# A change to a kernel

A Trainium2 kernel in raw Bass. Each change is traced through the code before it is run; then its result is given, and at the end why.

## The inputs

From the reference program:

~~~python
D_MODEL = 1024
BATCH = 1
SEQ = 256
DEPTH = 1
RG_WIDTH = 1024
RG_BLOCKS = 4
RG_BLOCK_DIM = RG_WIDTH // RG_BLOCKS
RG_CONV = 4
RG_C = 8.0
GDN_QK_HEADS = 8
GDN_V_HEADS = 16
GDN_DK = 128
GDN_DV = 128
GDN_KEY_DIM = GDN_QK_HEADS * GDN_DK
GDN_VAL_DIM = GDN_V_HEADS * GDN_DV
GDN_CONV = 4
GDN_CHUNK = 64
N_EXPERTS = 32
TOP_K = 4
D_EXPERT = 1024
SWIGLU_ALPHA = 1.702
SWIGLU_LIMIT = 7.0
MOE_BLOCK = 128
EPS = 1e-6
IN_SIZES = (RG_WIDTH, RG_WIDTH,
            GDN_KEY_DIM, GDN_KEY_DIM, GDN_VAL_DIM,
            GDN_VAL_DIM,
            GDN_V_HEADS, GDN_V_HEADS,
            D_MODEL, D_MODEL)
D_IN = 2 * RG_WIDTH + 2 * GDN_KEY_DIM + 2 * GDN_VAL_DIM + 2 * GDN_V_HEADS + 2 * D_MODEL
kernel_name = "hybrid_rglru_gdn_moe_block"
~~~

The reference program's inputs, by name, type and shape:

~~~text
x: float32 [1, 256, 1024]
norm_mix_w: float32 [1, 1024]
w_in: float32 [1, 1024, 10272]
rg_conv_w: float32 [1, 4, 1024]
rg_conv_b: float32 [1, 1024]
rg_gate_a_w: float32 [1, 4, 256, 256]
rg_gate_a_b: float32 [1, 4, 256]
rg_gate_x_w: float32 [1, 4, 256, 256]
rg_gate_x_b: float32 [1, 4, 256]
rg_lambda: float32 [1, 1024]
gdn_conv_w: float32 [1, 4, 4096]
gdn_A_log: float32 [1, 16]
gdn_dt_bias: float32 [1, 16]
gdn_norm_w: float32 [1, 128]
w_branch_rg: float32 [1, 1024, 1024]
w_branch_gdn: float32 [1, 2048, 1024]
w_out: float32 [1, 1024, 1024]
norm_ffn_w: float32 [1, 1024]
router_w: float32 [1, 1024, 32]
router_b: float32 [1, 32]
moe_w_gate_up: float32 [1, 32, 1024, 2048]
moe_b_gate_up: float32 [1, 32, 2048]
moe_w_down: float32 [1, 32, 1024, 1024]
moe_b_down: float32 [1, 32, 1024]
norm_final_w: float32 [1024]
~~~

## The kernel

This version passes the check below. Parts that the changes do not touch are left out, as marked.

~~~python
from contextlib import ExitStack
import numpy as np
import concourse.bass as bass
from concourse import mybir
F32 = mybir.dt.float32
I32 = mybir.dt.int32
ALU = mybir.AluOpType
ACT = mybir.ActivationFunctionType
AX = mybir.AxisListType.X
P = 128
D = 1024
T = 256
NT = T // P
KT = D // P
RGB = 4
RG_C = 8.0
QKH = 8
VH = 16
DK = 128
LEVELS = 7
NE = 32
TOP = 4
CAP = 64
FT = 8
LIMIT = 7.0
ALPHA = 1.702
EPS = 1e-6
BIG = 1e30
SLOT = 2048
NSLOT = 12
GELU_C = 0.7978845608028654
GELU_A = 0.044715
VEC = {}
_n = 0
for _name, _w in (("norm_mix", KT), ("rg_cw", 4 * KT), ("rg_cb", KT), ("ba", KT), ("bx", KT), ("lam", KT),
                  ("gdn_cw", QKH * 4 * 4), ("gdn_norm", 1), ("b_gu", NE * 2 * FT)):
    VEC[_name] = (_n, _w)
    _n += _w
NVEC = _n
ROW = {"router_b": (0, NE), "dt_bias": (32, VH), "A_log": (48, VH)}
NROW = 64
CON = {}
# ... lines 43 to 45 left out
    CON[_name] = (_n, _w)
    _n += _w
NCON = _n
def constants():
    s, c = np.arange(P)[:, None], np.arange(P)[None, :]
    con = np.zeros((P, NCON), np.float32)
    def put(name, v):
        o, w = CON[name]
        con[:, o:o + w] = v
    put("ident", s == c)
    put("tri_incl", s <= c)
    put("tri_strict", s < c)
    put("ones", 1.0)
    put("neg", np.where(c < s, -BIG, 0.0))
    masks = []
    for level in range(LEVELS):
        b = 2 ** level
        masks.append((s // (2 * b) == c // (2 * b)) & (s % (2 * b) < b) & (c % (2 * b) >= b))
    put("masks", np.concatenate(masks, axis=1))
    eye = (s == c).astype(np.float32)
    put("ident_qk", np.concatenate([0.5 * eye] * 2 + [0.5 * DK ** -0.5 * eye] * 2, axis=1))
    put("ident_half", 0.5 * eye)
    put("slots", np.tile(np.arange(CAP), 2)[None, :])
    return con
class Steps:
    def __init__(self, sem, names, rounds=1, lacking=(), before=0):
        self.sem, self.names, self.rounds, self.before = sem, names, rounds, before
        self.short = [n for n in names if n not in lacking]
        self.at = 0
    def _list(self, r):
        return self.short if isinstance(r, int) and r == self.rounds - 1 else self.names
    def ends(self, name, r=0):
        names = self._list(r)
        self.at %= len(names)
        assert names[self.at] == name, (name, names[self.at])
        self.at += 1
        return self.sem, 1
    def past(self, name, r=0):
        return self.sem, self.before + r * len(self.names) + self._list(r).index(name) + 1
def build(nc, x, vec, row, con, w_rg, w_rgg, w_ba, w_gdn, w_gates, w_bg, w_br, w_out, ffn_rows,
          moe_gu, moe_down, b_down, out):
    ctx = ExitStack()
    with ctx:
        def sb(name, shape, dt=F32):
            return ctx.enter_context(nc.sbuf_tensor(name, shape, dt))
        def sem(name):
            return ctx.enter_context(nc.semaphore(name))
        ring = sb("ring", [P, NSLOT, SLOT])
        h = sb("h", [P, NT, D])
        xnT = sb("xnT", [P, KT, T])
        mixT = sb("mixT", [P, KT, T])
        rgo = sb("rgo", [P, KT, T])
        og = sb("og", [P, VH, T])
        V = sb("V", [P, NVEC])
        R = sb("R", [P, NROW])
        C = sb("C", [P, NCON])
# ... lines 102 to 104 left out
        cqk = sb("cqk", [P, 2, T])
        cv = sb("cv", [P, 2, T])
        thq = sb("thq", [P, 2, T])
        thv = sb("thv", [P, 2, T])
        zraw = sb("zraw", [P, 2, T])
        zs = sb("zs", [P, 2, T])
        QK = sb("QK", [P, NT, 2, P])
        kt0 = sb("kt0", [P, P])
        attT = sb("attT", [P, NT, 2, P])
        MT = sb("MT", [P, NT, 2, P])
        MM = sb("MM", [P, 3, 4, P])
        XU = sb("XU", [P, 4, 2, P])
        vn = sb("vn", [P, NT, 2, P])
        vk = sb("vk", [P, 2, P])
        S1 = sb("S1", [P, 2, P])
# ... lines 120 to 142 left out
        PS = ctx.enter_context(nc.psum_tensor("PS", [P, 8, 512], F32))
        def vcol(name, i, n=1):
            o, _ = VEC[name]
            return V[:, bass.ds(o + i, n)]
        def con_(name, a=0, n=P):
            o, _ = CON[name]
            return C[:, o + a:o + a + n]
        ident, tri_incl, tri_strict = con_("ident"), con_("tri_incl"), con_("tri_strict")
        ones, neg = con_("ones"), con_("neg")
        def mask(level):
            return con_("masks", level * P)
        def bank(i):
            return PS[:, i, :]
        def bank3(i, a):
            return PS[:, i, :].rearrange("p (a n) -> p a n", a=a)
        def mid(ap, n):
            return ap.unsqueeze(1).broadcast_to([ap.shape[0], n, ap.shape[1]])
        def last(ap, n):
            return ap.unsqueeze(2).broadcast_to([ap.shape[0], ap.shape[1], n])
        x_loaded, con_loaded = sem("x_loaded"), sem("con_loaded")
        vec_loaded, row_loaded, ba_loaded = sem("vec_loaded"), sem("row_loaded"), sem("ba_loaded")
        loaded = [sem(f"loaded{s}") for s in range(NSLOT)]
        used = [sem(f"used{s}") for s in range(NSLOT)]
        rows_loaded, bdown_loaded, stored = sem("rows_loaded"), sem("bdown_loaded"), sem("stored")
        A_act = Steps(sem("a_act"), ["ss0", "ss1"])
        A_pool = Steps(sem("a_pool"), ["rstd"])
        A_dve = Steps(sem("a_dve"), ["pow", "ms", "pad", "xn0", "xn1", "ev0", "ev1", "ev2", "ev3"])
        A_pe = Steps(sem("a_pe"), ["tr0", "tr1", "tr2", "tr3"])
        SP_DVE = ["in_ba", "in_lam", "abs", "y2", "s_rec", "s", "s2",
# ... lines 172 to 197 left out
        Z_dve = Steps(sem("z_dve"), ["ss_o", "diag_o", "og"])
# ... lines 199 to 207 left out
                                     "exs", "sum", "rec", "gate0", "gate1", "pos1", "posm", "cmax",
                                     "c64", "c128", "c192", "csum", "csum2", "loops",
                                     "b0", "b1", "b2", "b3"])
        E_pe = Steps(sem("e_pe"), ["trS", "gather", "scatter"], before=1)
        E_pe0 = Steps(E_pe.sem, ["gather"])
        E_act = Steps(sem("e_act"), ["ST"] + [f"th{f}" for f in range(FT)] + ["xg", "Y"], before=1)
        E_act0 = Steps(E_act.sem, ["xg"])
        E_sel = ["S0", "S1", "SG0", "SG1", "next"]
        E_dve = Steps(sem("e_dve"), [s for f in range(FT) for s in (f"g{f}", f"u{f}", f"u1{f}", f"p{f}", f"hid{f}")]
                      + E_sel + ["y0", "y1", "y2", "y3"], before=len(E_sel))
        E_dve0 = Steps(E_dve.sem, E_sel)
        F_act = Steps(sem("f_act"), ["ss0", "ss1"])
        F_pool = Steps(sem("f_pool"), ["rstd"])
        F_dve = Steps(sem("f_dve"), ["ms", "o0", "o1"])
        S_RG, S_GDN, S_MIX, S_OUT = (0, 1, 2), (3, 4, 5), (6, 7, 8), (9, 10, 11, 0)
        fills = [0] * NSLOT
# ... lines 224 to 226 left out
        ring4 = ring[:, :, :].rearrange("p s (t k c) -> p s t k c", t=2, k=KT)
# ... lines 228 to 234 left out
        def r32(i):
            return rsc[:, 64 * i:64 * i + 64].rearrange("p (n e) -> p n e", n=NT)
# ... lines 237 to 243 left out
        hn = rgo[:, :, :].rearrange("p k t -> p (k t)").rearrange("p (n d) -> p n d", n=NT)
        rows = mixT[:, :, :].rearrange("p k t -> p (k t)").rearrange("p (n d) -> p n d", n=NT)
        ogf = og[:, :, :].rearrange("p k t -> p (k t)")
        gT, bdn = ogf[0:NE, 2816:2816 + T], ogf[0:NE, 3072:3072 + D]
        xg = ogf[:, 0:512].rearrange("p (k s) -> p k s", k=KT)
        hid = ogf[:, 512:1024].rearrange("p (k s) -> p k s", k=FT)
        Y = ogf[:, 1024:1536]
        ST = ogf[:, 1536:1792].rearrange("p (n t) -> p n t", n=NT)
        Ssel = ogf[:, 1792:1920].rearrange("p (n s) -> p n s", n=NT)
        SG = ogf[:, 1920:2176].rearrange("p (n s) -> p n s", n=NT)
        eg_, eu, eu1, ep, eth = (ogf[:, 2176 + 128 * i:2304 + 128 * i].rearrange("p (f s) -> p f s", f=2)
                                 for i in range(5))
        block = ctx.enter_context(nc.Block())
        @block.sync
        def _(sp):
            def fill(slot, n, src, width=SLOT):
                sp.wait_ge(used[slot], n - 1)
                sp.dma_start(ring[:, slot, 0:width], src).then_inc(loaded[slot], 16)
            sp.dma_start(h[:, :, :], x.rearrange("(n p) d -> p n d", p=P)).then_inc(x_loaded, 16)
            sp.dma_start(C[:, :], con).then_inc(con_loaded, 16)
            with sp.Fori(0, RGB) as i:
                fill(S_RG[0], i + 1, w_rg[bass.ds(i, 1), 0].rearrange("a p n -> (a p) n"))
                fill(S_RG[1], i + 1, w_rg[bass.ds(i, 1), 1].rearrange("a p n -> (a p) n"))
                fill(S_RG[2], i + 1, w_rgg[bass.ds(i, 1)].rearrange("a p n -> (a p) n"), D)
            with sp.Fori(0, QKH) as g:
                for j in range(3):
                    fill(S_GDN[j], g + 1, w_gdn[bass.ds(g, 1), j].rearrange("a p n -> (a p) n"))
            w_out_v = w_out.rearrange("(i k p) n -> i p k n", k=2, p=P)
            def fill_out(i):
                s = S_OUT[i]
                sp.wait_ge(used[s], fills[s] - 1)
                sp.dma_start(ring2[:, s, :, :], w_out_v[i]).then_inc(loaded[s], 16)
            for i in range(4):
                fill_out(i)
            def fill_mix(j):
                fill(S_MIX[0], j + 1, w_gates[bass.ds(j, 1)].rearrange("a p n -> (a p) n"))
                fill(S_MIX[1], j + 1, w_bg[bass.ds(j, 1)].rearrange("a p n -> (a p) n"))
                fill(S_MIX[2], j + 1, w_br[bass.ds(j, 1)].rearrange("a p n -> (a p) n"), D)
            fill_mix(0)
            def fill_expert(s, it, e):
                sp.wait_ge(used[s], fills[s] + it)
                if s < FT:
                    src = moe_gu[bass.ds(e, 1), s].rearrange("a p n -> (a p) n")
                    sp.dma_start(ring[:, s, :], src).then_inc(loaded[s], 16)
                else:
                    src = moe_down[bass.ds(e, 1)].rearrange("a (i k p) n -> (a i) p k n", k=2, p=P)[s - FT]
                    sp.dma_start(ring2[:, s, :, :], src).then_inc(loaded[s], 16)
            for s in (1, 2, 3, 4, 5):
                fill_expert(s, 0, 0)
            with sp.Fori(1, KT) as j:
                fill_mix(j)
            for s in (6, 7, 8, 9, 10, 11, 0):
                fill_expert(s, 0, 0)
            sp.wait_ge(*O_dve.past("loops"))
            n_it = sp.value_load(loops[0:1, 0:1], min_val=NE, max_val=4 * NE)
            with sp.Fori(1, n_it) as it:
                for s in range(NSLOT):
                    fill_expert(s, it, it % NE)
        @block.tensor
        def _(pe):
            mm, tr = nc.tensor.matmul, nc.tensor.transpose
            def transposes(src, steps, ready, evacuated, first):
                for b in range(4):
                    if b == 0:
                        pe.wait_ge(*ready)
                    for i in range(4):
                        k, n = 2 * b + i // 2, i % 2
                        ins = tr(PS[:, first + b, i * P:(i + 1) * P], src[:, n, k * P:(k + 1) * P], ident)
                    ins.then_inc(*steps.ends(f"tr{b}"))
# ... lines 313 to 328 left out
            def pair(bank_, slot, a=0, b=2 * KT):
                for i in range(a, b):
                    t, k = i // KT, i % KT
                    ins = mm(PS[:, bank_, t * T:(t + 1) * T], ring4[:, slot, t, k, :], xnT[:, k, :],
                             start=(k == 0), stop=(k == KT - 1))
                return ins
# ... lines 335 to 350 left out
            def load_wait(j, r):
                pe.wait_ge(loaded[S_GDN[j]], 16 * (r + 1))
# ... lines 353 to 360 left out
            def norm_sums(dst, src, r, steps, name):
                for i in range(4):
                    ins = mm(PS[:, TL, dst + i:dst + i + 1], src[:, i // 2, (i % 2) * P:(i % 2 + 1) * P], ones[:, 0:1],
                             start=True, stop=True)
                ins.then_inc(*steps.ends(name, r))
            def gdn_head(g, final):
                def z(a, b):
                    if final:
                        return
                    if a == 0:
                        load_wait(2, g + 1)
                        pe.wait_ge(qk_copied, g + 2)
                    ins = pair(PJ0, S_GDN[2], a, b)
                    if b == 2 * KT:
                        ins.then_inc(used[S_GDN[2]], 1)
# ... lines 376 to 500 left out
            mm(PS[:, 5, 2 * NE:3 * NE], ones, sel_[:, 0, :], start=True, stop=False)
            mm(PS[:, 5, 2 * NE:3 * NE], ones, sel_[:, 1, :], start=False, stop=True).then_inc(*O_pe.ends("pos"))
            pe.wait_ge(*O_dve.past("gate1"))
            for n in range(NT):
# ... lines 505 to 510 left out
                    ins = mm(PS[:, 2 * n + f, :], gT[:, n * P:(n + 1) * P], bdn[:, f * 512:(f + 1) * 512],
                             start=True, stop=True)
            ins.then_inc(*O_pe.ends("bd"))
            GU, XG, DN, SC = 0, 2, 3, 4
            def gather(steps, sel_done):
                pe.wait_ge(*sel_done)
                for k in range(KT):
                    for n in range(NT):
                        ins = mm(PS[:, XG, k * CAP:(k + 1) * CAP], hn[:, n, k * P:(k + 1) * P], Ssel[:, n, :],
                                 start=(n == 0), stop=(n == NT - 1))
                ins.then_inc(*steps.ends("gather"))
            pe.wait_ge(*O_dve.past("b3"))
            n_it = pe.value_load(loops[0:1, 0:1], min_val=NE, max_val=4 * NE)
            gather(E_pe0, E_dve0.past("SG1"))
            with pe.Fori(0, n_it) as it:
                pe.wait_ge(E_dve.sem, E_dve.before + it * len(E_dve.names))
                for n in range(NT):
                    ins = tr(PS[:, SC, n * P:(n + 1) * P], SG[:, n, :], ident)
                ins.then_inc(*E_pe.ends("trS"))
                pe.wait_ge(E_act.sem, E_act.before + it * len(E_act.names))
                for f in range(FT):
                    pe.wait_ge(loaded[f], 16 * (fills[f] + 1) + 16 * it)
                    if f >= 2:
                        pe.wait_ge(*E_dve.past(f"u{f - 2}", it))
                    for t in range(2):
                        for k in range(KT):
                            ins = mm(PS[:, GU + f % 2, t * CAP:(t + 1) * CAP],
                                     ring4[:, f, t, k, :], xg[:, k, :], start=(k == 0), stop=(k == KT - 1))
                    ins.then_inc(used[f], 1)
                gather(E_pe, E_dve.past("SG1", it))
                for f in range(FT):
                    s = FT + f // 2
                    if f % 2 == 0:
                        pe.wait_ge(loaded[s], 16 * (fills[s] + 1) + 16 * it)
                    pe.wait_ge(*E_dve.past(f"hid{f}", it))
                    for half in range(2):
                        ins = mm(PS[half * CAP:(half + 1) * CAP, DN, :], hid[:, f, :],
                                 ring2[:, s, f % 2, half * 512:(half + 1) * 512], start=(f == 0), stop=(f == FT - 1))
                    if f % 2:
                        ins.then_inc(used[s], 1)
                pe.wait_ge(*E_act.past("Y", it))
                for n in range(NT):
                    for half in range(2):
                        ins = mm(PS[:, SC + 2 * n + half, :], ST[half * CAP:(half + 1) * CAP, n, :],
                                 Y[half * CAP:(half + 1) * CAP, :], start=True, stop=True)
                ins.then_inc(*E_pe.ends("scatter"))
        @block.scalar
        def _(act):
            A = nc.scalar.activation
# ... lines 560 to 562 left out
            act.dma_start(W_r[:, :, :], w_ba[1]).then_inc(ba_loaded, 16)
            def flat(ap):
                return ap.rearrange("p a n -> p (a n)")
            def squares(src, steps):
                for n in range(NT):
                    A(flat(hn)[:, n * D:(n + 1) * D], src[:, n, :], ACT.Square,
                      accum_out=ss[:, 2, n:n + 1]).then_inc(*steps.ends(f"ss{n}"))
            act.wait_ge(x_loaded, 16)
            squares(h, A_act)
            act.wait_ge(*B_pe.past("ba"))
            A(tb.rearrange("p (n e) -> p n e", n=NT), PS[:, 4, 0:64].rearrange("p (n e) -> p n e", n=NT)[:, :, 0:VH],
              ACT.Tanh, scale=0.5).then_inc(*B_act.ends("tanh_b"))
            act.wait_ge(*B_dve.past("abs"))
            A(spy, spa, ACT.Exp, scale=-1.0).then_inc(*B_act.ends("exp_abs"))
# ... lines 577 to 613 left out
            def gdn_head(g, final):
# ... lines 615 to 643 left out
                if not final:
                    act.wait_ge(used[S_GDN[2]], g + 2)
                    act.wait_ge(*G_dve.past("s_z", g))
                    A(zraw[:, :, :], bank3(0, 2), ACT.Copy).then_inc(z_copied, 1)
            with act.Fori(0, QKH - 1) as g:
                gdn_head(g, False)
            gdn_head(QKH - 1, True)
            with act.Fori(0, KT) as j:
                act.wait_ge(used[S_MIX[0]], j + 1)
                act.wait_ge(M_dve.sem, j * len(M_dve.names))
                A(thq[:, :, :], bank3(0, 2), ACT.Tanh, scale=0.5).then_inc(*M_act.ends("tanh"))
            act.wait_ge(used[S_OUT[3]], fills[S_OUT[3]])
            act.dma_start(rows, ffn_rows).then_inc(rows_loaded, 16)
            act.dma_start(bdn[:, :], b_down).then_inc(bdown_loaded, 16)
            act.wait_ge(*O_dve.past("h3"))
            squares(h, O_act)
            act.wait_ge(*O_dve.past("negm"))
            for n in range(NT):
                A(exs[:, n, :], logits[:, n, :], ACT.Exp, bias=negm[:, n:n + 1]).then_inc(*O_act.ends(f"exp{n}"))
            act.wait_ge(*O_pe.past("trg"))
            A(gT[:, :], PS[0:NE, 6, 0:T], ACT.Copy).then_inc(*O_act.ends("gT"))
            act.wait_ge(*O_dve.past("loops"))
            n_it = act.value_load(loops[0:1, 0:1], min_val=NE, max_val=4 * NE)
            def copy_gathered(steps):
                A(flat(xg), bank(2), ACT.Copy).then_inc(*steps.ends("xg"))
            act.wait_ge(*E_pe0.past("gather"))
            copy_gathered(E_act0)
            with act.Fori(0, n_it) as it:
                act.wait_ge(*E_pe.past("trS", it))
                A(flat(ST), PS[:, 4, 0:T], ACT.Copy).then_inc(*E_act.ends("ST"))
                for f in range(FT):
                    act.wait_ge(*E_dve.past(f"g{f}", it))
                    A(eth[:, f % 2, 0:CAP], eg_[:, f % 2, 0:CAP], ACT.Tanh, scale=0.5 * ALPHA)\
                        .then_inc(*E_act.ends(f"th{f}"))
                act.wait_ge(*E_pe.past("gather", it))
                copy_gathered(E_act)
                act.wait_ge(used[NSLOT - 1], fills[NSLOT - 1] + 1 + it)
                A(Y, bank(3), ACT.Copy, scale=0.5).then_inc(*E_act.ends("Y"))
            act.wait_ge(E_dve.sem, E_dve.before + n_it * len(E_dve.names))
            squares(h, F_act)
        @block.vector
        def _(dve):
            v = nc.vector
            def convolution(src, dst, tap, bias, steps, names, r):
                if bias is None:
                    ins = v.tensor_scalar(dst, src[:, 3:3 + T], tap(3), None, ALU.mult)
                else:
                    ins = v.tensor_scalar(dst, src[:, 3:3 + T], tap(3), bias, ALU.mult, ALU.add)
                ins.then_inc(*steps.ends(names[0], r))
                for j in range(3):
                    dve.wait_ge(*steps.past(names[j], r))
                    v.scalar_tensor_tensor(dst, src[:, j:j + T], tap(j), dst, ALU.mult, ALU.add)\
                        .then_inc(*steps.ends(names[j + 1], r))
            v.memset(half_pow[:, :], -0.5).then_inc(*A_dve.ends("pow"))
            dve.wait_ge(*A_act.past("ss1"))
# ... lines 699 to 709 left out
            B = B_dve
# ... lines 711 to 720 left out
            v.tensor_scalar(spp, spy, 2.0, None, ALU.add).then_inc(*B.ends("y2"))
# ... lines 722 to 760 left out
            with dve.Fori(0, RGB) as i:
                S = C_dve
# ... lines 763 to 782 left out
                v.scalar_tensor_tensor(m_i, m_i, 1.0, ta[:, :, :], ALU.add, ALU.mult).then_inc(*S.ends("mult"))
# ... lines 784 to 788 left out
            S = Ct_dve
# ... lines 790 to 802 left out
            def out_norm(steps, pe_steps, pool_steps, g, r):
                dve.wait_ge(*pe_steps.past("ss_o", r))
                v.tensor_scalar(ss[:, 0, :], PS[:, 7, 4:8], 1.0 / DK, EPS, ALU.mult, ALU.add)\
                    .then_inc(*steps.ends("ss_o", r))
                dve.wait_ge(*pool_steps.past("r_o", r))
                v.tensor_tensor(diag[:, :, :], mid(con_("ident_half"), 4), last(ss[:, 1, :], P), ALU.mult)\
                    .then_inc(*steps.ends("diag_o", r))
                dve.wait_ge(*pe_steps.past("bc_o", r))
                v.tensor_tensor(og[:, bass.ds(g, 2), :], ow[:, :, :], bank3(4, 2), ALU.mult)\
                    .then_inc(*steps.ends("og", r))
            def gdn_head(g, g_before):
                S = G_dve
# ... lines 815 to 896 left out
                v.scalar_tensor_tensor(ow[:, :, :], bank3(5, 2), vcol("gdn_norm", 0), zs[:, :, :], ALU.mult, ALU.mult)\
# ... lines 898 to 903 left out
            with dve.Fori(0, KT) as j:
                S = M_dve
# ... lines 906 to 915 left out
            S = O_dve
            def step(name):
                dve.wait_ge(*S.past(name))
# ... lines 919 to 981 left out
            for c_, k in ((c64, 1), (c128, 2), (c192, 3)):
                v.tensor_scalar(c_, cmax, float(CAP * k), float(NE), ALU.is_gt, ALU.mult)\
                    .then_inc(*S.ends(f"c{CAP * k}"))
            step("c192")
            v.tensor_tensor(c64, c64, c128, ALU.add).then_inc(*S.ends("csum"))
            step("csum")
            v.tensor_tensor(c64, c64, c192, ALU.add).then_inc(*S.ends("csum2"))
            step("csum2")
            v.tensor_scalar(loops[:, :], c64, float(NE), None, ALU.add).then_inc(*S.ends("loops"))
            step("loops")
            dve.wait_ge(*O_pe.past("bd"))
            for i in range(4):
                n, f = i // 2, i % 2
                hh = h[:, n, f * 512:(f + 1) * 512]
                v.tensor_tensor(hh, hh, bank(i), ALU.add).then_inc(*S.ends(f"b{i}"))
            n_it = dve.value_load(loops[0:1, 0:1], min_val=NE, max_val=4 * NE)
            def select(steps, e, r):
                for n in range(NT):
                    v.tensor_scalar(Ssel[:, n, :], con_("slots", 0, CAP), posm[:, n, bass.ds(e, 1)], None,
                                    ALU.is_equal).then_inc(*steps.ends(f"S{n}"))
                for n in range(NT):
                    v.tensor_scalar(SG[:, n, :], con_("slots", 0, 2 * CAP), posm[:, n, bass.ds(e, 1)],
                                    gate[:, n, bass.ds(e, 1)], ALU.is_equal, ALU.mult)\
                        .then_inc(*steps.ends(f"SG{n}"))
                dve.wait_ge(*steps.past("SG1", r))
                v.tensor_scalar(posm[:, :, bass.ds(e, 1)], posm[:, :, bass.ds(e, 1)], -float(CAP), None, ALU.add)\
                    .then_inc(*steps.ends("next"))
            step("b3")
            dve.wait_ge(*Z_dve.past("og"))
            select(E_dve0, 0, 0)
            dve.wait_ge(*E_dve0.past("next"))
            o_b, _ = VEC["b_gu"]
            with dve.Fori(0, n_it) as it:
                S = E_dve
                e = it % NE
                for f in range(FT):
                    b = f % 2
                    bank_g, bank_u = PS[:, b, 0:CAP], PS[:, b, CAP:2 * CAP]
                    dve.wait_ge(used[f], fills[f] + 1 + it)
                    v.tensor_scalar(eg_[:, b, 0:CAP], bank_g, V[:, bass.ds(e * 2 * FT + (o_b + f), 1)], LIMIT,
                                    ALU.add, ALU.min).then_inc(*S.ends(f"g{f}"))
                    v.tensor_scalar(eu[:, b, 0:CAP], bank_u, V[:, bass.ds(e * 2 * FT + (o_b + FT + f), 1)], LIMIT,
                                    ALU.add, ALU.min).then_inc(*S.ends(f"u{f}"))
                    dve.wait_ge(*S.past(f"u{f}", it))
                    v.tensor_scalar(eu1[:, b, 0:CAP], eu[:, b, 0:CAP], -LIMIT, 1.0, ALU.max, ALU.add)\
                        .then_inc(*S.ends(f"u1{f}"))
                    dve.wait_ge(*S.past(f"u1{f}", it))
                    v.tensor_tensor(ep[:, b, 0:CAP], eu1[:, b, 0:CAP], eg_[:, b, 0:CAP], ALU.mult)\
                        .then_inc(*S.ends(f"p{f}"))
                    dve.wait_ge(*S.past(f"p{f}", it))
                    dve.wait_ge(*E_act.past(f"th{f}", it))
                    v.scalar_tensor_tensor(hid[:, f, :], eth[:, b, 0:CAP], 1.0, ep[:, b, 0:CAP], ALU.add, ALU.mult)\
                        .then_inc(*S.ends(f"hid{f}"))
                select(S, (it + 1) % NE, it)
                dve.wait_ge(*E_pe.past("scatter", it))
                for i in range(4):
                    n, f = i // 2, i % 2
                    hh = h[:, n, f * 512:(f + 1) * 512]
                    v.tensor_tensor(hh, hh, bank(4 + i), ALU.add).then_inc(*S.ends(f"y{i}"))
                dve.wait_ge(*S.past("y3", it))
            S = F_dve
            dve.wait_ge(*F_act.past("ss1"))
            v.tensor_scalar(ss[:, 3, 0:2], ss[:, 2, 0:2], 1.0 / D, EPS, ALU.mult, ALU.add).then_inc(*S.ends("ms"))
# ... lines 1045 to 1049 left out
        def _(pool):
            tt = nc.gpsimd.tensor_tensor
            def rsqrt(dst, src, n, ends):
                tt(dst[:, 0:n], src[:, 0:n], half_pow[:, 0:n], ALU.pow).then_inc(*ends)
            pool.wait_ge(*A_dve.past("ms"))
            rsqrt(ss[:, 1, :], ss[:, 3, :], 2, A_pool.ends("rstd"))
            def gdn_head(g):
                pool.wait_ge(*G_dve.past("ss_o", g))
                rsqrt(ss[:, 1, :], ss[:, 0, :], 4, G_pool.ends("r_o", g))
                pool.wait_ge(*G_dve.past("ss_qk", g))
                rsqrt(ss[:, 3, :], ss[:, 2, :], 4, G_pool.ends("r_qk", g))
                pool.wait_ge(*G_dve.past("M3", g))
                for lv in range(LEVELS):
                    if lv == 3:
                        pool.wait_ge(*G_dve.past("U", g))
                    if lv > 3:
                        pool.wait_ge(*G_pe.past(f"P1_{lv - 3}", g))
                    tt(MM[:, lv % 3, :, :], MT[:, :, :, :].rearrange("p a b c -> p (a b) c"), mid(mask(lv), 4),
                       ALU.mult).then_inc(*G_pool.ends(f"MM{lv}", g))
            with pool.Fori(0, QKH) as g:
                gdn_head(g)
            pool.wait_ge(*Z_dve.past("ss_o"))
            rsqrt(ss[:, 1, :], ss[:, 0, :], 4, Z_pool.ends("r_o"))
            pool.wait_ge(*O_dve.past("ms"))
            rsqrt(ss[:, 1, :], ss[:, 3, :], 2, O_pool.ends("rstd"))
            pool.wait_ge(*F_dve.past("ms"))
            rsqrt(ss[:, 1, :], ss[:, 3, :], 2, F_pool.ends("rstd"))
            pool.wait_ge(*F_dve.past("o1"))
            pool.dma_start(out.rearrange("(n p) d -> p n d", p=P), hn).then_inc(stored, 16)
            pool.wait_ge(stored, 16)
def kernel(**inputs):
# ... lines 1081 to 1084 left out
    def cols(v):
        return v.reshape(-1, P).T
# ... lines 1087 to 1090 left out
    vec = np.concatenate([
# ... lines 1092 to 1094 left out
        cols(a["rg_lambda"][0]),
        gcw.transpose(3, 2, 0, 1).reshape(P, QKH * 16),
        a["gdn_norm_w"][0].reshape(P, 1),
        a["moe_b_gate_up"][0].reshape(NE * 2 * FT, P).T,
    ], axis=1)
    row = np.broadcast_to(np.concatenate([a["router_b"][0], a["gdn_dt_bias"][0], a["gdn_A_log"][0]])[None], (P, NROW))
    ffn_rows = np.broadcast_to(np.stack([a["norm_ffn_w"][0], a["norm_final_w"]])[None], (P, 2, D))
    w_in = a["w_in"][0]
    o_b = 2 * D + 2 * D + 2 * 2 * D
    tiles = w_in[:, :o_b].reshape(KT, P, o_b // P, P).transpose(2, 1, 0, 3)
    gate_tiles = w_in[:, o_b + 2 * VH:].reshape(KT, P, 2 * KT, P).transpose(2, 1, 0, 3)
    def pieces(order, src):
        return src[np.array(order)].reshape(-1, 2, P, D).transpose(0, 2, 1, 3).reshape(-1, P, SLOT)
    rg_x, rg_y, q, k, v, z = 0, 8, 16, 24, 32, 48
# ... lines 1109 to 1114 left out
    w_ba = np.stack([w_in[:, o_b:o_b + 2 * VH], a["router_w"][0]]).reshape(2, KT, P, 32).transpose(0, 2, 1, 3)
    w_bg = a["w_branch_gdn"][0].reshape(VH, P, KT, P).transpose(2, 1, 0, 3).reshape(KT, P, SLOT)
    w_br = a["w_branch_rg"][0].reshape(KT, P, KT, P).transpose(2, 1, 0, 3).reshape(KT, P, D)
    moe_gu = a["moe_w_gate_up"][0].reshape(NE, KT, P, 2, FT, P).transpose(0, 4, 2, 3, 1, 5).reshape(NE, FT, P, SLOT)
    nc = bacc.Bacc("TRN2", target_bir_lowering=False, num_devices=1)
    arrays, args = {}, []
    for name, v_ in (("x", a["x"][0]), ("vec", vec), ("row", row), ("con", constants()),
                     ("w_rg", w_rg.reshape(RGB, 2, P, SLOT)), ("w_rgg", w_rgg), ("w_ba", w_ba),
                     ("w_gdn", w_gdn.reshape(QKH, 3, P, SLOT)), ("w_gates", w_gates), ("w_bg", w_bg), ("w_br", w_br),
                     ("w_out", a["w_out"][0]), ("ffn_rows", ffn_rows), ("moe_gu", moe_gu),
                     ("moe_down", a["moe_w_down"][0]), ("b_down", a["moe_b_down"][0])):
        v_ = np.ascontiguousarray(v_)
        assert v_.dtype == f32
        arrays[name] = v_
        args.append(nc.dram_tensor(name, v_.shape, F32, kind="ExternalInput").ap())
    args.append(nc.dram_tensor("out", (T, D), F32, kind="ExternalOutput").ap())
# ... lines 1131 to 1134 left out
~~~

## The check

Each version is built for the chip and then run in the instruction-level simulator with its race detector on. The run must end, and the outputs must be finite and agree with the reference within bounds. A version can fail by a data race, a semaphore race, a deadlock, NaN or inf, wrong values, a read of memory that it has not written, or a refusal by the build. The simulator fills memory that was never written with NaN and refuses most reads of bytes that still belong to an earlier tile. The race detector takes semaphore waits and drains, with what follows from them, as order. Queue order serves between TensorE's matmuls and transposes, except in the row-tile case below; on another engine it does not order a compute instruction's write after an earlier compute instruction's read, whatever the distance. It also counts as data races, when nothing orders them, two engines on one PSUM bank and 32-partition quadrant, reads included; two matmuls from different row tiles of one tiling mode into one bank and quadrant; and two Pool instructions in which different Q7 cores both read or both write the same 16 partitions, the cores being counted from each operand's start partition. A wait on an engine's compute instruction covers its earlier compute instructions. Most reads of SBUF or PSUM bytes last written under another tensor's name are refused, padding included.

## Change 1, to the kernel above

~~~diff
--- before.py
+++ after.py
@@ -33,7 +33,7 @@
 VEC = {}
 _n = 0
 for _name, _w in (("norm_mix", KT), ("rg_cw", 4 * KT), ("rg_cb", KT), ("ba", KT), ("bx", KT), ("lam", KT),
-                  ("gdn_cw", QKH * 4 * 4), ("gdn_norm", 1), ("b_gu", NE * 2 * FT)):
+                  ("gdn_cw", QKH * 4 * 4), ("gdn_norm", 1)):
     VEC[_name] = (_n, _w)
     _n += _w
 NVEC = _n
@@ -83,7 +83,7 @@
     def past(self, name, r=0):
         return self.sem, self.before + r * len(self.names) + self._list(r).index(name) + 1
 def build(nc, x, vec, row, con, w_rg, w_rgg, w_ba, w_gdn, w_gates, w_bg, w_br, w_out, ffn_rows,
-          moe_gu, moe_down, b_down, out):
+          moe_gu, moe_down, b_gu, b_down, out):
     ctx = ExitStack()
     with ctx:
         def sb(name, shape, dt=F32):
@@ -164,6 +164,7 @@
         loaded = [sem(f"loaded{s}") for s in range(NSLOT)]
         used = [sem(f"used{s}") for s in range(NSLOT)]
         rows_loaded, bdown_loaded, stored = sem("rows_loaded"), sem("bdown_loaded"), sem("stored")
+        bgu_loaded = sem("bgu_loaded")
         A_act = Steps(sem("a_act"), ["ss0", "ss1"])
         A_pool = Steps(sem("a_pool"), ["rstd"])
         A_dve = Steps(sem("a_dve"), ["pow", "ms", "pad", "xn0", "xn1", "ev0", "ev1", "ev2", "ev3"])
@@ -208,14 +209,14 @@
                                      "exs", "sum", "rec", "gate0", "gate1", "pos1", "posm", "cmax",
                                      "c64", "c128", "c192", "csum", "csum2", "loops",
                                      "b0", "b1", "b2", "b3"])
-        E_pe = Steps(sem("e_pe"), ["trS", "gather", "scatter"], before=1)
-        E_pe0 = Steps(E_pe.sem, ["gather"])
-        E_act = Steps(sem("e_act"), ["ST"] + [f"th{f}" for f in range(FT)] + ["xg", "Y"], before=1)
-        E_act0 = Steps(E_act.sem, ["xg"])
-        E_sel = ["S0", "S1", "SG0", "SG1", "next"]
-        E_dve = Steps(sem("e_dve"), [s for f in range(FT) for s in (f"g{f}", f"u{f}", f"u1{f}", f"p{f}", f"hid{f}")]
-                      + E_sel + ["y0", "y1", "y2", "y3"], before=len(E_sel))
-        E_dve0 = Steps(E_dve.sem, E_sel)
+        E_pe0 = Steps(sem("e_pe"), ["gather", "trX"])
+        E_pe = Steps(E_pe0.sem, ["trS", "gather", "trH", "trX", "scatter"], before=2)
+        E_act0 = Steps(sem("e_act"), ["xg", "xT"])
+        E_act = Steps(E_act0.sem, ["th", "ST", "xg", "hidT", "xT", "Y"], before=2)
+        E_dve0 = Steps(sem("e_dve"), ["S0", "S1", "SG0", "SG1", "next"])
+        E_dve = Steps(E_dve0.sem, ["S0", "S1", "g", "u", "p", "hid", "SG0", "SG1", "next", "y0", "y1", "y2", "y3"],
+                      before=5)
+        onehot_ready = sem("onehot_ready")
         F_act = Steps(sem("f_act"), ["ss0", "ss1"])
         F_pool = Steps(sem("f_pool"), ["rstd"])
         F_dve = Steps(sem("f_dve"), ["ms", "o0", "o1"])
@@ -245,14 +246,18 @@
         rows = mixT[:, :, :].rearrange("p k t -> p (k t)").rearrange("p (n d) -> p n d", n=NT)
         ogf = og[:, :, :].rearrange("p k t -> p (k t)")
         gT, bdn = ogf[0:NE, 2816:2816 + T], ogf[0:NE, 3072:3072 + D]
-        xg = ogf[:, 0:512].rearrange("p (k s) -> p k s", k=KT)
-        hid = ogf[:, 512:1024].rearrange("p (k s) -> p k s", k=FT)
-        Y = ogf[:, 1024:1536]
-        ST = ogf[:, 1536:1792].rearrange("p (n t) -> p n t", n=NT)
-        Ssel = ogf[:, 1792:1920].rearrange("p (n s) -> p n s", n=NT)
-        SG = ogf[:, 1920:2176].rearrange("p (n s) -> p n s", n=NT)
-        eg_, eu, eu1, ep, eth = (ogf[:, 2176 + 128 * i:2304 + 128 * i].rearrange("p (f s) -> p f s", f=2)
-                                 for i in range(5))
+        bgu = xnT[:, :, :].rearrange("p k t -> p (k t)")[0:NE, :]
+        eg_, eu, ehid, Y = (ogf[:, 512 * i:512 * (i + 1)] for i in range(4))
+        ST = ogf[:, 2048:2304].rearrange("p (n t) -> p n t", n=NT)
+        Ssel = ogf[:, 2304:2432].rearrange("p (n s) -> p n s", n=NT)
+        SG = ogf[:, 2432:2688].rearrange("p (n s) -> p n s", n=NT)
+        onehot = ogf[0:NE, 2688:2688 + CAP]
+        def flat3(t):
+            return t[:, :, :].rearrange("p a n -> p (a n)")
+        def by_tile(t):
+            return flat3(t).rearrange("p (b h s) -> p b h s", h=2, s=CAP)
+        xgs, eth = flat3(zraw), flat3(thv)
+        xT, hidT = by_tile(cqk), by_tile(cv)
         block = ctx.enter_context(nc.Block())
         @block.sync
         def _(sp):
@@ -511,40 +516,57 @@
                     ins = mm(PS[:, 2 * n + f, :], gT[:, n * P:(n + 1) * P], bdn[:, f * 512:(f + 1) * 512],
                              start=True, stop=True)
             ins.then_inc(*O_pe.ends("bd"))
-            GU, XG, DN, SC = 0, 2, 3, 4
-            def gather(steps, sel_done):
+            GATE, UP, XG, DN, SC = 0, 1, 2, 3, 4
+            def gather(steps, sel_done, r):
                 pe.wait_ge(*sel_done)
-                for k in range(KT):
-                    for n in range(NT):
-                        ins = mm(PS[:, XG, k * CAP:(k + 1) * CAP], hn[:, n, k * P:(k + 1) * P], Ssel[:, n, :],
-                                 start=(n == 0), stop=(n == NT - 1))
-                ins.then_inc(*steps.ends("gather"))
+                for n in range(NT):
+                    for half in range(2):
+                        ins = mm(PS[half * CAP:(half + 1) * CAP, XG, :], Ssel[:, n, :],
+                                 hn[:, n, half * 512:(half + 1) * 512], start=(n == 0), stop=(n == NT - 1))
+                ins.then_inc(*steps.ends("gather", r))
+            def tiles_turned(bank_, src, steps, name, r):
+                for b in range(4):
+                    ins = tr(PS[:, bank_, b * P:(b + 1) * P], src[:, b * P:(b + 1) * P], ident)
+                ins.then_inc(*steps.ends(name, r))
             pe.wait_ge(*O_dve.past("b3"))
             n_it = pe.value_load(loops[0:1, 0:1], min_val=NE, max_val=4 * NE)
-            gather(E_pe0, E_dve0.past("SG1"))
+            gather(E_pe0, E_dve0.past("S1"), 0)
+            pe.wait_ge(*E_act0.past("xg"))
+            tiles_turned(SC + 1, xgs, E_pe0, "trX", 0)
+            pe.wait_ge(*E_act0.past("xT"))
+            pe.wait_ge(bgu_loaded, 16)
             with pe.Fori(0, n_it) as it:
+                pe.wait_ge(onehot_ready, it + 1)
+                for k in range(-1, KT):
+                    if k >= 0:
+                        pe.wait_ge(loaded[k], 16 * (fills[k] + 1) + 16 * it)
+                    for t, bank_ in enumerate((GATE, UP)):
+                        for half in range(2):
+                            c0 = t * D + half * 512
+                            if k < 0:
+                                lhsT, rhs = onehot, bgu[:, c0:c0 + 512]
+                            else:
+                                lhsT, rhs = xT[:, k % 4, k // 4, :], ring[:, k, c0:c0 + 512]
+                            ins = mm(PS[half * CAP:(half + 1) * CAP, bank_, :], lhsT, rhs,
+                                     start=(k < 0), stop=(k == KT - 1))
+                    if k >= 0:
+                        ins.then_inc(used[k], 1)
                 pe.wait_ge(E_dve.sem, E_dve.before + it * len(E_dve.names))
                 for n in range(NT):
                     ins = tr(PS[:, SC, n * P:(n + 1) * P], SG[:, n, :], ident)
-                ins.then_inc(*E_pe.ends("trS"))
-                pe.wait_ge(E_act.sem, E_act.before + it * len(E_act.names))
-                for f in range(FT):
-                    pe.wait_ge(loaded[f], 16 * (fills[f] + 1) + 16 * it)
-                    if f >= 2:
-                        pe.wait_ge(*E_dve.past(f"u{f - 2}", it))
-                    for t in range(2):
-                        for k in range(KT):
-                            ins = mm(PS[:, GU + f % 2, t * CAP:(t + 1) * CAP],
-                                     ring4[:, f, t, k, :], xg[:, k, :], start=(k == 0), stop=(k == KT - 1))
-                    ins.then_inc(used[f], 1)
-                gather(E_pe, E_dve.past("SG1", it))
+                ins.then_inc(*E_pe.ends("trS", it))
+                gather(E_pe, E_dve.past("S1", it), it)
+                pe.wait_ge(*E_dve.past("hid", it))
+                tiles_turned(SC + 2, ehid, E_pe, "trH", it)
+                pe.wait_ge(*E_act.past("xg", it))
+                tiles_turned(SC + 1, xgs, E_pe, "trX", it)
+                pe.wait_ge(*E_act.past("hidT", it))
                 for f in range(FT):
                     s = FT + f // 2
                     if f % 2 == 0:
                         pe.wait_ge(loaded[s], 16 * (fills[s] + 1) + 16 * it)
-                    pe.wait_ge(*E_dve.past(f"hid{f}", it))
                     for half in range(2):
-                        ins = mm(PS[half * CAP:(half + 1) * CAP, DN, :], hid[:, f, :],
+                        ins = mm(PS[half * CAP:(half + 1) * CAP, DN, :], hidT[:, f % 4, f // 4, :],
                                  ring2[:, s, f % 2, half * 512:(half + 1) * 512], start=(f == 0), stop=(f == FT - 1))
                     if f % 2:
                         ins.then_inc(used[s], 1)
@@ -553,7 +575,7 @@
                     for half in range(2):
                         ins = mm(PS[:, SC + 2 * n + half, :], ST[half * CAP:(half + 1) * CAP, n, :],
                                  Y[half * CAP:(half + 1) * CAP, :], start=True, stop=True)
-                ins.then_inc(*E_pe.ends("scatter"))
+                ins.then_inc(*E_pe.ends("scatter", it))
         @block.scalar
         def _(act):
             A = nc.scalar.activation
@@ -660,25 +682,28 @@
             act.wait_ge(*O_dve.past("negm"))
             for n in range(NT):
                 A(exs[:, n, :], logits[:, n, :], ACT.Exp, bias=negm[:, n:n + 1]).then_inc(*O_act.ends(f"exp{n}"))
+            act.dma_start(bgu, b_gu).then_inc(bgu_loaded, 16)
             act.wait_ge(*O_pe.past("trg"))
             A(gT[:, :], PS[0:NE, 6, 0:T], ACT.Copy).then_inc(*O_act.ends("gT"))
             act.wait_ge(*O_dve.past("loops"))
             n_it = act.value_load(loops[0:1, 0:1], min_val=NE, max_val=4 * NE)
-            def copy_gathered(steps):
-                A(flat(xg), bank(2), ACT.Copy).then_inc(*steps.ends("xg"))
             act.wait_ge(*E_pe0.past("gather"))
-            copy_gathered(E_act0)
+            A(xgs, bank(2), ACT.Copy).then_inc(*E_act0.ends("xg"))
+            act.wait_ge(*E_pe0.past("trX"))
+            A(flat(cqk[:, :, :]), bank(5), ACT.Copy).then_inc(*E_act0.ends("xT"))
             with act.Fori(0, n_it) as it:
+                act.wait_ge(*E_dve.past("g", it))
+                A(eth, eg_, ACT.Tanh, scale=0.5 * ALPHA).then_inc(*E_act.ends("th", it))
                 act.wait_ge(*E_pe.past("trS", it))
-                A(flat(ST), PS[:, 4, 0:T], ACT.Copy).then_inc(*E_act.ends("ST"))
-                for f in range(FT):
-                    act.wait_ge(*E_dve.past(f"g{f}", it))
-                    A(eth[:, f % 2, 0:CAP], eg_[:, f % 2, 0:CAP], ACT.Tanh, scale=0.5 * ALPHA)\
-                        .then_inc(*E_act.ends(f"th{f}"))
+                A(flat(ST), PS[:, 4, 0:T], ACT.Copy).then_inc(*E_act.ends("ST", it))
                 act.wait_ge(*E_pe.past("gather", it))
-                copy_gathered(E_act)
+                A(xgs, bank(2), ACT.Copy).then_inc(*E_act.ends("xg", it))
+                act.wait_ge(*E_pe.past("trH", it))
+                A(flat(cv[:, :, :]), bank(6), ACT.Copy).then_inc(*E_act.ends("hidT", it))
+                act.wait_ge(*E_pe.past("trX", it))
+                A(flat(cqk[:, :, :]), bank(5), ACT.Copy).then_inc(*E_act.ends("xT", it))
                 act.wait_ge(used[NSLOT - 1], fills[NSLOT - 1] + 1 + it)
-                A(Y, bank(3), ACT.Copy, scale=0.5).then_inc(*E_act.ends("Y"))
+                A(Y, bank(3), ACT.Copy, scale=0.5).then_inc(*E_act.ends("Y", it))
             act.wait_ge(E_dve.sem, E_dve.before + n_it * len(E_dve.names))
             squares(h, F_act)
         @block.vector
@@ -998,47 +1023,41 @@
             def select(steps, e, r):
                 for n in range(NT):
                     v.tensor_scalar(Ssel[:, n, :], con_("slots", 0, CAP), posm[:, n, bass.ds(e, 1)], None,
-                                    ALU.is_equal).then_inc(*steps.ends(f"S{n}"))
+                                    ALU.is_equal).then_inc(*steps.ends(f"S{n}", r))
+            def select_weighted(steps, e, r):
                 for n in range(NT):
                     v.tensor_scalar(SG[:, n, :], con_("slots", 0, 2 * CAP), posm[:, n, bass.ds(e, 1)],
                                     gate[:, n, bass.ds(e, 1)], ALU.is_equal, ALU.mult)\
-                        .then_inc(*steps.ends(f"SG{n}"))
+                        .then_inc(*steps.ends(f"SG{n}", r))
+                v.tensor_scalar(onehot, ones[0:NE, 0:CAP], C[0:NE, bass.ds(e + CON["ident"][0], 1)], None, ALU.mult)\
+                    .then_inc(onehot_ready, 1)
                 dve.wait_ge(*steps.past("SG1", r))
                 v.tensor_scalar(posm[:, :, bass.ds(e, 1)], posm[:, :, bass.ds(e, 1)], -float(CAP), None, ALU.add)\
-                    .then_inc(*steps.ends("next"))
+                    .then_inc(*steps.ends("next", r))
             step("b3")
-            dve.wait_ge(*Z_dve.past("og"))
             select(E_dve0, 0, 0)
-            dve.wait_ge(*E_dve0.past("next"))
-            o_b, _ = VEC["b_gu"]
+            select_weighted(E_dve0, 0, 0)
             with dve.Fori(0, n_it) as it:
                 S = E_dve
-                e = it % NE
-                for f in range(FT):
-                    b = f % 2
-                    bank_g, bank_u = PS[:, b, 0:CAP], PS[:, b, CAP:2 * CAP]
-                    dve.wait_ge(used[f], fills[f] + 1 + it)
-                    v.tensor_scalar(eg_[:, b, 0:CAP], bank_g, V[:, bass.ds(e * 2 * FT + (o_b + f), 1)], LIMIT,
-                                    ALU.add, ALU.min).then_inc(*S.ends(f"g{f}"))
-                    v.tensor_scalar(eu[:, b, 0:CAP], bank_u, V[:, bass.ds(e * 2 * FT + (o_b + FT + f), 1)], LIMIT,
-                                    ALU.add, ALU.min).then_inc(*S.ends(f"u{f}"))
-                    dve.wait_ge(*S.past(f"u{f}", it))
-                    v.tensor_scalar(eu1[:, b, 0:CAP], eu[:, b, 0:CAP], -LIMIT, 1.0, ALU.max, ALU.add)\
-                        .then_inc(*S.ends(f"u1{f}"))
-                    dve.wait_ge(*S.past(f"u1{f}", it))
-                    v.tensor_tensor(ep[:, b, 0:CAP], eu1[:, b, 0:CAP], eg_[:, b, 0:CAP], ALU.mult)\
-                        .then_inc(*S.ends(f"p{f}"))
-                    dve.wait_ge(*S.past(f"p{f}", it))
-                    dve.wait_ge(*E_act.past(f"th{f}", it))
-                    v.scalar_tensor_tensor(hid[:, f, :], eth[:, b, 0:CAP], 1.0, ep[:, b, 0:CAP], ALU.add, ALU.mult)\
-                        .then_inc(*S.ends(f"hid{f}"))
+                dve.wait_ge(onehot_ready, it + 1)
+                dve.wait_ge(E_dve.sem, E_dve.before + it * len(E_dve.names))
                 select(S, (it + 1) % NE, it)
+                dve.wait_ge(used[KT - 1], fills[KT - 1] + 1 + it)
+                v.tensor_scalar(eg_, bank(0), LIMIT, None, ALU.min).then_inc(*S.ends("g", it))
+                v.tensor_scalar(eu, bank(1), LIMIT, -LIMIT, ALU.min, ALU.max).then_inc(*S.ends("u", it))
+                dve.wait_ge(*S.past("u", it))
+                v.scalar_tensor_tensor(ehid, eu, 1.0, eg_, ALU.add, ALU.mult).then_inc(*S.ends("p", it))
+                dve.wait_ge(*S.past("p", it))
+                dve.wait_ge(*E_act.past("th", it))
+                v.scalar_tensor_tensor(ehid, eth, 1.0, ehid, ALU.add, ALU.mult).then_inc(*S.ends("hid", it))
+                dve.wait_ge(*E_pe.past("trS", it))
+                select_weighted(S, (it + 1) % NE, it)
                 dve.wait_ge(*E_pe.past("scatter", it))
                 for i in range(4):
                     n, f = i // 2, i % 2
                     hh = h[:, n, f * 512:(f + 1) * 512]
-                    v.tensor_tensor(hh, hh, bank(4 + i), ALU.add).then_inc(*S.ends(f"y{i}"))
-                dve.wait_ge(*S.past("y3", it))
+                    v.tensor_tensor(hh, hh, bank(4 + i), ALU.add).then_inc(*S.ends(f"y{i}", it))
+            dve.wait_ge(E_dve.sem, E_dve.before + n_it * len(E_dve.names))
             S = F_dve
             dve.wait_ge(*F_act.past("ss1"))
             v.tensor_scalar(ss[:, 3, 0:2], ss[:, 2, 0:2], 1.0 / D, EPS, ALU.mult, ALU.add).then_inc(*S.ends("ms"))
@@ -1095,7 +1114,6 @@
         cols(a["rg_lambda"][0]),
         gcw.transpose(3, 2, 0, 1).reshape(P, QKH * 16),
         a["gdn_norm_w"][0].reshape(P, 1),
-        a["moe_b_gate_up"][0].reshape(NE * 2 * FT, P).T,
     ], axis=1)
     row = np.broadcast_to(np.concatenate([a["router_b"][0], a["gdn_dt_bias"][0], a["gdn_A_log"][0]])[None], (P, NROW))
     ffn_rows = np.broadcast_to(np.stack([a["norm_ffn_w"][0], a["norm_final_w"]])[None], (P, 2, D))
@@ -1115,14 +1133,13 @@
     w_ba = np.stack([w_in[:, o_b:o_b + 2 * VH], a["router_w"][0]]).reshape(2, KT, P, 32).transpose(0, 2, 1, 3)
     w_bg = a["w_branch_gdn"][0].reshape(VH, P, KT, P).transpose(2, 1, 0, 3).reshape(KT, P, SLOT)
     w_br = a["w_branch_rg"][0].reshape(KT, P, KT, P).transpose(2, 1, 0, 3).reshape(KT, P, D)
-    moe_gu = a["moe_w_gate_up"][0].reshape(NE, KT, P, 2, FT, P).transpose(0, 4, 2, 3, 1, 5).reshape(NE, FT, P, SLOT)
     nc = bacc.Bacc("TRN2", target_bir_lowering=False, num_devices=1)
     arrays, args = {}, []
     for name, v_ in (("x", a["x"][0]), ("vec", vec), ("row", row), ("con", constants()),
                      ("w_rg", w_rg.reshape(RGB, 2, P, SLOT)), ("w_rgg", w_rgg), ("w_ba", w_ba),
                      ("w_gdn", w_gdn.reshape(QKH, 3, P, SLOT)), ("w_gates", w_gates), ("w_bg", w_bg), ("w_br", w_br),
-                     ("w_out", a["w_out"][0]), ("ffn_rows", ffn_rows), ("moe_gu", moe_gu),
-                     ("moe_down", a["moe_w_down"][0]), ("b_down", a["moe_b_down"][0])):
+                     ("w_out", a["w_out"][0]), ("ffn_rows", ffn_rows), ("moe_gu", a["moe_w_gate_up"][0].reshape(NE, KT, P, SLOT)),
+                     ("moe_down", a["moe_w_down"][0]), ("b_gu", a["moe_b_gate_up"][0]), ("b_down", a["moe_b_down"][0])):
         v_ = np.ascontiguousarray(v_)
         assert v_.dtype == f32
         arrays[name] = v_
~~~

### Trace

1. Hunks, in the diff's order.
 - `VEC` loses `b_gu`, so `V` narrows by 512 columns; `build` gains the argument `b_gu`; new semaphore `bgu_loaded`.
 - `E_pe0/E_pe`, `E_act0/E_act` and `E_dve0/E_dve` get new step lists with `before` 2, 2 and 5; new semaphore `onehot_ready`.
 - `og` is re-cut: `eg_`, `eu`, `ehid`, `Y` at 0:2048, `ST` 2048:2304, `Ssel` 2304:2432, `SG` 2432:2688, `onehot` 2688:2752. `bgu` lies over `xnT`, `xgs` over `zraw`, `eth` over `thv`, `xT` over `cqk`, `hidT` over `cv`.
 - PE: the tokens become the stationary operand, banks 0 to 3 are GATE, UP, XG, DN, and transposes use banks 4, 5 and 6.
 - ACT: `bgu` DMA, then whole-bank copies.
 - DVE: `select` is split; `select` moves to the top of the loop; the waits on `Z_dve.past("og")`, `E_dve0.past("next")` and the per-`f` waits go.
 - Host: `moe_gu` is a plain reshape, and `b_gu` is passed whole.

2. Step counts. PE order per trip is trS, gather, trH, trX, scatter, which is the list of 5, after 2 before the loop. ACT order is th, ST, xg, hidT, xT, Y, which is the list of 6, after 2. DVE order is S0, S1, g, u, p, hid, SG0, SG1, next, y0 to y3, which is 13, after 5. On trip 0, `E_dve.past("S1", 0)` is 7; on trip 5 it is 5 + 65 + 2 = 72; on the last trip of 32, trip 31, it is 5 + 403 + 2 = 410. The assertions in `ends` hold, since `lacking` is empty.

3. Layout. `gather` puts slot s and columns half*512 on partitions half*64 + s of bank 2. Block b, when transposed, gives `xT[:, b, half, s]`, so k = b + 4*half, and `xT[:, k % 4, k // 4, :]` matches for k = 0, 5 and 7. `hidT` follows the same rule for f. `moe_gu` row k*128 + p holds gate columns 0:1024 and up columns 1024:2048, as the removed reshape also took them, and `c0 = t * D + half * 512` agrees. `Y` keeps the 0.5 scale for tanh + 1.

4. The bias matmul. `onehot` is [32, 64], `bgu` is [32, 2048] and `xnT` has 8 * 256 = 2048 columns. Does `start=(k < 0)` on half 1 clear the sums of half 0? Halves are partitions 0-63 and 64-127. The Trainium skill's PSUM page bounds a first matmul's clearing to the bank and the 32-partition quadrants it writes, so these halves are disjoint. Both the 32-row and the 128-row operands start at partition 0. The group is opened once per half and closed at k = 7.

5. Are `bgu` bytes free? The DMA is issued after `act.wait_ge(*O_dve.past("negm"))`. The negated maximum needs the logits, hence the router matmuls; PE reads `bgu` only after `pe.wait_ge(bgu_loaded, 16)`. The write is made under the name `xnT`, the tensor it is read as.

6. `onehot`. DVE writes the first one before the loop and increments to 1; PE waits for `it + 1`. The rewrite for the next expert comes after `dve.wait_ge(*E_pe.past("trS", it))`, and trS follows the bias matmuls on PE. That wait also covers `SG`, which trS reads.

7. Banks 0 and 1. DVE reads them at g and u after `used[7]`. PE's next writes wait for `onehot_ready` at it + 2, whose increment comes later on DVE than g and u. Closed by `pe.wait_ge(onehot_ready, it + 1)`. Bank 2 is rewritten by the next gather after xg was waited for; banks 4 to 7 are rewritten after `E_dve.before + it * len(E_dve.names)`, which covers y3 of the last trip.

8. The removed `dve.wait_ge(*Z_dve.past("og"))`. Were the old `og` bytes still in use when `Ssel` is first written? The lines in which the mix matmuls wait and read `og` are left out. DVE has since waited for `O_pe.past("bd")`, which is issued far behind the mix matmuls on PE, so PE's reads of `og` lie behind it. The part of this order that rests on unseen lines is not decisive for what follows.

9. `Ssel`, the buffer whose rewrite moved. Writers are the two `v.tensor_scalar(Ssel[:, n, :], ...)` in `select`; the reader is PE's `gather`, as the stationary operand.
 Before the loop DVE runs `select(E_dve0, 0, 0)`, raising the semaphore to 2. PE then passes `gather(E_pe0, E_dve0.past("S1"), 0)` at 2 and starts reading `Ssel` for expert 0: eight matmuls, all of which take `Ssel[:, n, :]`.
 DVE meanwhile runs `select_weighted(E_dve0, 0, 0)`: SG0, SG1, onehot, a wait on its own SG1, next. The semaphore reaches 5.
 Trip 0 on DVE: `dve.wait_ge(onehot_ready, 0 + 1)` is met by DVE's own increment. `dve.wait_ge(E_dve.sem, 5 + 0)` is met by DVE's own five. Then `select(S, 1, 0)` writes `Ssel` for expert 1.
 Question: does any wait on DVE up to this point cover `E_pe0`'s gather? The waits since `b3` are `S.past("b3")`, `steps.past("SG1")`, `onehot_ready` and `E_dve.sem`, and every one of these semaphores is raised by DVE alone. The latest wait on PE is `O_pe.past("bd")`, which PE issues before it waits for b3 and before the gather. So nothing orders the write after the read.
 In the earlier version the loop's `select` stood behind `dve.wait_ge(used[f], ...)`, whose matmuls come after the first gather on PE. Here the wait on `used[KT - 1]` stands after `select`.

10. Do later trips share this? On trip 1 the previous reader is gather of trip 0. DVE has waited for `E_pe.past("scatter", 0)`, which is later on PE than that gather. A middle trip such as 16 and the last trip 31 close in the same way. Only trip 0 is open, and it runs on every input, since `n_it` is at least 32.

11. Remaining buffers. `xgs` is rewritten by ACT after trX of the previous use; `cqk` is rewritten after trX of this trip, which lies behind the expert matmuls. `hidT` in `cv` is rewritten after trH(it), behind the down matmuls of the trip before. `ehid` is rewritten at p after `used[7]` of the same trip, behind the previous trH on PE. `eth` is rewritten after g(it), behind the previous hid on DVE. `Y` and `ST` are rewritten by ACT behind trS and `used[11]` of the new trip, both behind the previous scatter.

12. Operands. DVE ops with a PSUM input take one; `scalar_tensor_tensor` on `eu`, `eg_`, `ehid`, `eth` uses SBUF operands from partition 0. `onehot`'s inputs `ones[0:NE, 0:CAP]` and the column of `C` start at partition 0. Nothing here suggests a refusal.

13. Weighing. The layout, counts and bias path hold by the lines above. One open pair remains: the DVE write of `Ssel` on trip 0 against the PE read in the gather before the loop. It is unordered on every schedule, and a detector that takes only waits and drains as order between two engines should report it at the first trip, before any output is compared. If the write also lands early, expert 0 would gather the wrong tokens, but the race should be met first. The forecast is a data race on `Ssel`.

Verdict before the run: it fails with a data race (chance of passing: 4 in 100).

### Result

The version failed with a data race.

~~~text
RaceCondition: Single-core race (core 0)
WRITE(og) without proper synchronization with prior op READ(og) which is PE instruction #1806, but this WRITE is only synchronized with PE instructions through #1804.
Prior Instruction I-990 :  PE Matmult out=[dt.float32@PS_set+263168:[[4096, 64], [1, 512]]] in=[dt.float32@rgo_set+512:[[2048, 128], [1, 512]], dt.float32@og_set+2304:[[4096, 128], [1, 64]]] start_tensor_calc=True stop_tensor_calc=False tile_size=(128, 64) tile_position=(0, 64) 
Current Instruction I-2276 : DVE TensorScalarPtr out=[dt.float32@og_set+2304:[[4096, 128], [1, 64]]] in=[dt.float32@C_set+2176:[[2304, 128], [1, 64]], dt.float32@MT_set:R[DVE_tmp_2281][[512, 128], [1, 1]]] op0=AluOpType.is_equal reverse0=False op1=AluOpType.bypass reverse1=False apply_transpose=False is_tensor_scalar_addr=False is_scalar_tensor_tensor=False is_tensor_tensor_scan=False negate_second_output=False  update:S[e_dve]++1
~~~

## Trying a fix

Step 9 found this. The unsynchronized write is DVE's `Ssel[:, 0, :]` at og+2304; the prior read, PE #1806, is the pre-loop gather's n = 0, half 1 matmul (rgo+512, tile_position (0, 64)). DVE is ordered only through #1804. A wait for `E_pe0` gather is missing.

~~~diff
--- before.py
+++ after.py
@@ -1038,4 +1038,5 @@
             select(E_dve0, 0, 0)
             select_weighted(E_dve0, 0, 0)
+            dve.wait_ge(*E_pe0.past("gather"))
             with dve.Fori(0, n_it) as it:
                 S = E_dve
~~~

The gather's increment sits on its last matmul, so the wait for count 1 covers all eight reads of `Ssel` before trip 0 rewrites it. Later trips keep the scatter wait. No deadlock follows: that gather needs only b3 and S1, both issued earlier on DVE. No count or space changes. The remaining risk is a fault in the loop or in the reused `xnT`, `zraw`, `thv`, `cqk` and `cv` that the race hid; the printed waits appear to cover those. Chance of passing: 91 in 100.

The patched version passed the check.

The run confirms that the one wait removes the race and that the rest passes in the simulator; the patched version was not run on a chip. It cures the fault. DVE gives up overlap of trip 0's `select` with the first gather. Moving `select` behind the `used[KT - 1]` wait would also order it, at the cost of the earlier rewrite on every trip. The forecast's "all eight reads" is false: that gather issues NT * 2 = 4 matmuls.

## Why change 1 failed

The deciding rule, that only waits or drains order two engines, is the check's. In the earlier version the loop's `select` stood behind `dve.wait_ge(used[f], ...)`, whose matmuls follow the first gather on PE. The Trainium skill's architecture page calls unsynchronised concurrent access a real hazard, so a chip could gather wrong tokens (not run).

The trace in hindsight. The forecast before the run of change 1 was right, and step 9 decided it. One number there is false: "eight matmuls". The new gather issues NT times two halves, 2 * 2 = 4. The finding does not depend on that count.

Step 8 rested partly on left-out lines, and step 5 on unseen router lines. The patched version passes with the same `og`, `xnT`, `cqk` and `cv` layouts, which settles those doubts for the simulator, along with the bank and operand checks in steps 4, 7, 11 and 12.

To carry over. When a buffer's rewrite moves ahead of other work in a loop, find for trip 0 a wait that covers the last read made before the loop, directly or through another engine's waits. Waits on semaphores that only the writing engine raises add no order against another engine's reads.
